# A change to a kernel

A Trainium2 kernel in Tile for eight cores. Each change is traced through the code before it is run; then its result is given, and at the end why.

## The inputs

From the reference program:

~~~python
D_MODEL = 1024
BATCH = 1
SEQ = 256
DEPTH = 2
CHUNK = 64
HEAD_DIM = 64
A_HEADS = 8
A_WIDTH = A_HEADS * HEAD_DIM
A_LEFT_CHUNKS = 8
A_BAND = (A_LEFT_CHUNKS + 1) * CHUNK
REL_CLIP = 256
POOL_WINDOWS = (2, 4, 8, 16)
POOL_GROUPS = 4
POOL_GROUP_DIM = 128
B_WIDTH = POOL_GROUPS * POOL_GROUP_DIM
C_HEADS = 4
C_QK_WIDTH = C_HEADS * 2 * HEAD_DIM
C_V_DIM = 2 * HEAD_DIM
C_WIDTH = C_HEADS * C_V_DIM
Q_BLOCK = 128
ROPE_THETA = 500000.0
ROPE_DIM = HEAD_DIM // 4
N_BRANCH = 3
IN_SIZES = [A_WIDTH] * 3 + [B_WIDTH] + [C_QK_WIDTH] * 2 + [C_WIDTH] + [D_MODEL] * N_BRANCH
D_IN = sum(IN_SIZES)
N_EXPERTS = 64
TOP_K = 8
N_GROUPS = 8
TOPK_GROUPS = 4
EXPERT_DIM = 256
ROUTED_SCALE = 2.5
DISPATCH_BLOCK = 128
DN_ALPHA = (2 * DEPTH) ** 0.25
DN_BETA = (8 * DEPTH) ** -0.25
LN_EPS = 1e-5
RMS_EPS = 1e-5
kernel_name = "hybrid_chunk_causal_moe_trunk"
_drawn_inputs = setup_float32
def setup_float32(seed: int = 0) -> dict:
    key = jax.random.key(0)
    ks = jax.random.split(key, 24)
    L, D, E, F = DEPTH, D_MODEL, N_EXPERTS, EXPERT_DIM
    def nrm(k, shape, scale):
        return jax.random.normal(k, shape, jnp.float32) * scale
    return {
        "x": nrm(ks[0], (BATCH, SEQ, D), 1.0),
        "w_in": nrm(ks[1], (L, D, D_IN), D ** -0.5),
        "rel_bias": nrm(ks[2], (L, A_HEADS, 2 * REL_CLIP + 1), 0.2),
        "pool_w": nrm(ks[3], (L, POOL_GROUPS, POOL_GROUP_DIM, POOL_GROUP_DIM), POOL_GROUP_DIM ** -0.5),
        "pool_scale": 1.0 + nrm(ks[4], (L, B_WIDTH), 0.05),
        "lambda_q1": nrm(ks[5], (L, HEAD_DIM), 0.1),
        "lambda_k1": nrm(ks[6], (L, HEAD_DIM), 0.1),
        "lambda_q2": nrm(ks[7], (L, HEAD_DIM), 0.1),
        "lambda_k2": nrm(ks[8], (L, HEAD_DIM), 0.1),
        "subln_g": 1.0 + nrm(ks[9], (L, C_V_DIM), 0.05),
        "w_branch_a": nrm(ks[10], (L, A_WIDTH, D), A_WIDTH ** -0.5),
        "w_branch_b": nrm(ks[11], (L, B_WIDTH, D), B_WIDTH ** -0.5),
        "w_branch_c": nrm(ks[12], (L, C_WIDTH, D), C_WIDTH ** -0.5),
        "w_out": nrm(ks[13], (L, D, D), D ** -0.5 * DN_BETA),
        "ln1_g": 1.0 + nrm(ks[14], (L, D), 0.05),
        "ln1_b": nrm(ks[15], (L, D), 0.02),
        "router_w": nrm(ks[16], (L, D, E), D ** -0.5),
        "router_bias": nrm(ks[17], (L, E), 0.01),
        "expert_w_gate_up": nrm(ks[18], (L, E, D, 2 * F), D ** -0.5),
        "expert_w_down": nrm(ks[19], (L, E, F, D), F ** -0.5 * DN_BETA),
        "shared_w_gate_up": nrm(ks[20], (L, D, 2 * F), D ** -0.5),
        "shared_w_down": nrm(ks[21], (L, F, D), F ** -0.5 * DN_BETA),
        "ln2_g": 1.0 + nrm(ks[22], (L, D), 0.05),
        "ln2_b": nrm(ks[23], (L, D), 0.02),
    }
def setup_float32(seed=0):
    import zlib
    import numpy as np
    out = dict(_drawn_inputs(seed))
    spreads = {}
    factors = {}
    for name, (base, spread) in spreads.items():
        noise = np.random.default_rng([zlib.crc32(name.encode()), seed]).standard_normal(out[name].shape)
        drawn = base * np.exp(spread * noise) if base else spread * noise
        out[name] = __import__('jax').numpy.asarray(drawn.astype(out[name].dtype))
    for name, factor in factors.items():
        out[name] = (out[name] * factor).astype(out[name].dtype)
    return out
def setup_inputs():
    return {k: jnp.asarray(v).astype(jnp.bfloat16) for k, v in setup_float32(0).items()}
~~~

## The kernel

This version passes the check below. Parts that the changes do not touch are left out, as marked.

~~~python
import numpy as np
import concourse.bass as bass
from concourse import mybir
BF = mybir.dt.bfloat16
F16 = mybir.dt.float16
F32 = mybir.dt.float32
ALU = mybir.AluOpType
ACT = mybir.ActivationFunctionType
AX = mybir.AxisListType
ALL = ("core_a", "core_b", "hbm")
GROUPS = [list(range(8))]
ALPHA = 4 ** 0.25
NEG = -60000.0
def input_shard_spec():
    return {
        "rel_bias": (None, ALL, None),
        "pool_w": (None, ("core_a", "core_b"), None, "hbm"),
        "pool_scale": (None, ALL),
        "w_branch_a": (None, None, ALL),
        "w_branch_b": (None, None, ALL),
        "w_branch_c": (None, None, ALL),
        "expert_w_gate_up": (None, ALL, None, None),
        "expert_w_down": (None, ALL, None, None),
        "shared_w_down": (None, ALL, None),
    }
def _tables():
    p = np.arange(128)
    ident = np.eye(128)
    perm = np.zeros((128, 128))
    cos = np.ones((128, 256))
# ... lines 31 to 52 left out
    iota = np.ones((128, 1)) * (np.arange(64) + 1)[None, :]
    common = np.concatenate([ident, perm, cos, sin, mrow, q2, blk, sel4, tri, np.ones((128, 128)), iota], 1)
    t = np.arange(256)
    per = []
    for r in range(8):
# ... lines 58 to 65 left out
        per.append(np.concatenate([cos[:, q], sin[:, q], mask, m], 1))
    return common.astype(np.float16), np.stack(per).astype(np.float16)
def kernel(tc, ins, outs):
    import contextlib
    with contextlib.ExitStack() as st:
        st.enter_context(tc.manual_schedule())
        _Kernel(tc, ins, outs, st).run()
class _Kernel:
    def __init__(self, tc, ins, outs, st):
        self.tc, self.ins, self.outs, self.nc = tc, ins, outs, tc.nc
        self.pool = st.enter_context(tc.sbuf_pool(name="sb", bufs=1))
        self.wp = st.enter_context(tc.sbuf_pool(name="wp", bufs=1))
        self.ep = st.enter_context(tc.sbuf_pool(name="ep", bufs=8))
        self.wk = st.enter_context(tc.sbuf_pool(name="wk", bufs=1))
        self.psum = st.enter_context(tc.psum_pool(name="ps", bufs=8))
        self.hist = []
        self.gate = None
    def bank(self, name, dt=F32):
        return self.psum.tile([128, 512 if dt == F32 else 1024], dt, tag="b", name=name)
    def after(self, inst, prev, why):
        self.tc.add_manual_dep(inst, prev.name, mybir.DependencyInfo(mybir.DependencyClass.Sync, mybir.DependencyReason.DATA), reason=why)
    def load(self, out, in_, depth=3):
        d = self.nc.sync.dma_start(out=out, in_=in_).ins
        if self.gate is not None:
            self.after(d, self.gate, "exchange first")
            self.gate = None
        if depth and len(self.hist) >= depth:
            self.after(d, self.hist[-depth], "few weight loads in flight")
        self.hist.append(d)
    def load_wz(self, l, depth):
        wz = self.wp.tile([128, 8, 1088], BF, name="wz", tag="wz")
        src = self.ins["w_in"][l].rearrange("(k p) c -> p k c", p=128)
        pid, hd = self.pid, self.hd
        for base, mul, w, o in (
            (2560, hd * 128, 128, 256), (2048, hd * 128, 128, 128),
            (0, pid * 64, 64, 0), (512, pid * 64, 64, 64),
            (3072, hd * 128, 128, 448), (1024, pid * 64, 64, 384), (1536, hd * 128, 128, 576),
            (3584, pid * 128, 128, 704), (4608, pid * 128, 128, 832), (5632, pid * 128, 128, 960),
        ):
            self.load(wz[:, :, o:o + w], src[:, :, bass.ds(mul + base, w)], depth)
        return wz
    def load_mixer_a(self, l, depth):
        wp, ins, load = self.wp, self.ins, self.load
        d = {}
        G = d["G"] = wp.tile([128, 2, 256], BF, name="G", tag="G")
        rb = ins["rel_bias"][l, 0]
        for i in range(2):
            load(G[:, i, :], bass.AP(tensor=rb.tensor, offset=rb.offset + 1 + 128 * i, ap=[[1, 128], [1, 256]]), depth)
        pw = d["pw"] = wp.tile([128, 64], BF, name="pw", tag="pw")
        load(pw[:], ins["pool_w"][l, 0], depth)
        psc = d["psc"] = wp.tile([128, 1], BF, name="psc", tag="psc")
        load(psc[64:128, :], ins["pool_scale"][l].rearrange("(d o) -> d o", o=1), depth)
        sg = d["sg"] = wp.tile([128, 1], BF, name="sg", tag="sg")
        load(sg[:], ins["subln_g"][l].rearrange("(d o) -> d o", o=1), depth)
        return d
    def load_mixer_b(self, l, d, depth):
        wp, ins, load = self.wp, self.ins, self.load
        wab = d["wab"] = wp.tile([128, 8, 128], BF, name="wab", tag="wab")
        wc = d["wc"] = wp.tile([128, 4, 128], BF, name="wc", tag="wc")
        load(wab[0:64], ins["w_branch_a"][l].rearrange("(r p) c -> p r c", p=64), depth)
        load(wab[64:128], ins["w_branch_b"][l].rearrange("(r p) c -> p r c", p=64), depth)
        load(wc[:], ins["w_branch_c"][l].rearrange("(r p) c -> p r c", p=128), depth)
    def load_wo(self, l, d, part, depth):
        if part == 0:
            d["wo"] = self.wp.tile([128, 8, 1024], BF, name="wo", tag="wo")
        s = self.ins["w_out"][l].rearrange("(r p) c -> p r c", p=128)
        self.load(d["wo"][:, 2 * part:2 * part + 2, :], s[:, 2 * part:2 * part + 2, :], depth)
    def load_router(self, l, d, depth):
        wp, ins, load = self.wp, self.ins, self.load
        rw = d["rw"] = wp.tile([128, 8, 64], BF, name="rw", tag="rw")
        load(rw[:], ins["router_w"][l].rearrange("(k p) c -> p k c", p=128), depth)
        rbb = d["rbb"] = wp.tile([32, 64], BF, name="rbb", tag="rbb")
        load(rbb[:], ins["router_bias"][l].partition_broadcast(32), depth)
    def load_shared(self, l, d, depth):
        wp, ins, load = self.wp, self.ins, self.load
        wsg = d["wsg"] = wp.tile([128, 8, 64], BF, name="wsg", tag="wsg")
        ssrc = ins["shared_w_gate_up"][l].rearrange("(k p) c -> p k c", p=128)
        for u in range(2):
            load(wsg[:, :, 32 * u:32 * u + 32], ssrc[:, :, bass.ds(self.pid * 32 + 256 * u, 32)], depth)
        wsd = d["wsd"] = wp.tile([32, 1024], BF, name="wsd", tag="wsd")
        load(wsd[:], ins["shared_w_down"][l], depth)
    def load_expert(self, l, e, depth=3):
        gu = self.ep.tile([128, 8, 512], BF, name="gu", tag="gu")
        s = self.ins["expert_w_gate_up"][l, e].rearrange("(k p) c -> p k c", p=128)
        for h in range(2):
            self.load(gu[:, 4 * h:4 * h + 4, :], s[:, 4 * h:4 * h + 4, :], depth)
        dn = self.ep.tile([128, 2, 1024], BF, name="dn", tag="dn")
        self.load(dn[:], self.ins["expert_w_down"][l, e].rearrange("(k p) c -> p k c", p=128), depth)
        return gu, dn
    def layer_norm(self, t32, l, which, outs):
        nc, wk, V, mm = self.nc, self.wk, self.nc.vector, self.nc.tensor.matmul
        st6 = wk.tile([128, 6], F32, name="st6", tag="st6")
        V.bn_stats(st6[:], t32[:])
        mv = wk.tile([128, 2], F32, name="mv", tag="mv")
# ... lines 160 to 163 left out
        tot = wk.tile([128, 2], F32, name="tot", tag="tot")
        V.tensor_copy(tot[:], pm[:, 0:2])
        nvar = wk.tile([128, 1], F32, name="nvar", tag="nvar")
        V.scalar_tensor_tensor(out=nvar[:], in0=tot[:, 0:1], scalar=tot[:, 0:1], in1=tot[:, 1:2], op0=ALU.mult, op1=ALU.subtract)
        rstd = wk.tile([128, 1], F32, name="rstd", tag="rstd")
        V.tensor_scalar(out=rstd[:], in0=nvar[:], scalar1=-1.0, scalar2=1e-5, op0=ALU.mult, op1=ALU.add)
        nc.gpsimd.tensor_tensor(out=rstd[:], in0=rstd[:], in1=self.mhalf[:], op=ALU.pow)
        u = wk.tile([128, 256], F32, name="u", tag="u")
        V.scalar_tensor_tensor(out=u[:], in0=t32[:], scalar=tot[:, 0:1], in1=self.lnb[:, l, 2 * which, :], op0=ALU.subtract, op1=ALU.mult)
        for o in outs:
            V.scalar_tensor_tensor(out=o[:], in0=u[:], scalar=rstd[:], in1=self.lnb[:, l, 2 * which + 1, :], op0=ALU.mult, op1=ALU.add)
    def collective(self, outs, sems=1):
        return self.tc.collective(replica_groups=GROUPS, shared_outs=outs, sems=sems)
    def run(self):
        nc, tc, ins, pool, wk, bank = self.nc, self.tc, self.ins, self.pool, self.wk, self.bank
        V, S, mm = nc.vector, nc.scalar, nc.tensor.matmul
        pid = self.pid = nc.partition_id()
        half = self.half = pid % 2
        self.hd = pid // 2
        import ml_dtypes
        common, per = _tables()
        common_d = nc.inline_tensor(common, name="common_tab")
        per_d = nc.inline_tensor(per, name="per_tab")
        identb_d = nc.inline_tensor(np.eye(128).astype(ml_dtypes.bfloat16), name="identb_tab")
        n1 = 128 + 128 + 256 + 256 + 192
        xf = ins["x"][0]
        xin = [wk.tile([128, 1024], BF, name=f"xin{i}", tag="ysl", bufs=2) for i in range(2)]
        identb = pool.tile([128, 128], BF, name="identb")
        tab = pool.tile([128, common.shape[1]], F16, name="tab")
        ptab = pool.tile([128, per.shape[2]], F16, name="ptab")
        xres0 = pool.tile([128, 256], BF, name="xres0")
        lamin = pool.tile([128, 4, 2, 64], BF, name="lamin")
        lnp = wk.tile([4, 2, 4, 256], BF, name="lnp", tag="ysb")
        S.dma_start(out=identb[:], in_=identb_d[:, :])
        nc.sync.dma_start(out=xin[0][:], in_=xf[0:128, :])
        S.dma_start(out=xin[1][:], in_=xf[128:256, :])
        S.dma_start(out=tab[:, 0:n1], in_=common_d[:, 0:n1])
        wz = self.load_wz(0, 0)
        nc.sync.dma_start(out=ptab[:], in_=per_d[bass.ds(pid, 1)].rearrange("o p c -> (o p) c"))
        mix = self.load_mixer_a(0, 0)
        for n, k in enumerate(("lambda_q1", "lambda_k1", "lambda_q2", "lambda_k2")):
            nc.sync.dma_start(out=lamin[:, n].rearrange("p l d -> p (l d)"), in_=ins[k].rearrange("l d -> (l d)").partition_broadcast(128))
        nc.sync.dma_start(out=tab[:, n1:], in_=common_d[:, n1:])
        self.load_mixer_b(0, mix, 0)
        for n, k in enumerate(("ln1_g", "ln1_b", "ln2_g", "ln2_b")):
            nc.sync.dma_start(out=lnp[:, :, n, :], in_=ins[k].rearrange("l (j f) -> j l f", j=4))
        for j in range(4):
            nc.sync.dma_start(out=xres0[32 * j:32 * j + 32, :], in_=xf[bass.ds(pid * 32, 32), j * 256:(j + 1) * 256])
        for part in range(4):
            self.load_wo(0, mix, part, 3)
        self.load_router(0, mix, 3)
        self.load_shared(0, mix, 3)
        experts = [self.load_expert(0, e) for e in range(8)]
        o = 0
        cut = {}
        for nm, w in (("ident", 128), ("perm", 128), ("cos", 256), ("sin", 256), ("mrow", 192), ("q2", 128), ("blk", 128), ("sel4", 128), ("tri", 128), ("ones", 128), ("iota", 64)):
            cut[nm] = tab[:, o:o + w]
            o += w
        ident = cut["ident"]
        cosq, sinq, maskc, mg = ptab[:, 0:128], ptab[:, 128:256], ptab[:, 256:512], ptab[:, 512:1024]
        mhalf = self.mhalf = pool.tile([128, 1], F32, name="mhalf")
        V.memset(mhalf[:], -0.5)
        xTc = wk.tile([128, 8, 256], BF, name="xT0", tag="xc")
        for i in range(2):
            pt = bank("pt", BF)
            for c in range(8):
                nc.tensor.transpose(pt[:, c * 128:(c + 1) * 128], xin[i][:, c * 128:(c + 1) * 128], identb[:])
            for a in range(2):
                (V.tensor_copy if a else S.copy)(
                    xTc[:, 4 * a:4 * a + 4, 128 * i:128 * i + 128],
                    pt[:, 512 * a:512 * a + 512].rearrange("p (c t) -> p c t", c=4))
        lnb = self.lnb = pool.tile([128, 2, 4, 256], BF, name="lnb")
        lamv = pool.tile([128, 2], F32, name="lamv")
        ident32 = pool.tile([128, 128], F32, name="ident32")
        blk32 = self.blk32 = pool.tile([128, 128], F32, name="blk32")
        sel4b = pool.tile([4, 128], BF, name="sel4b")
        LAM0 = [0.8 - 0.6 * float(np.exp(-0.3 * l)) for l in range(2)]
        def setup_lambda():
            lp = wk.tile([128, 2, 2, 64], F32, name="lp", tag="th", bufs=2)
            V.tensor_mul(lp[:], lamin[:, 0:4:2], lamin[:, 1:4:2])
            ls = pool.tile([128, 2, 2], F32, name="ls")
            V.tensor_reduce(out=ls[:], in_=lp[:], axis=AX.X, op=ALU.add)
            le = pool.tile([128, 2, 2], F32, name="le")
            S.activation(le[:], ls[:], ACT.Exp)
            V.tensor_sub(lamv[:], le[:, 0, :], le[:, 1, :])
            for l in range(2):
                V.tensor_scalar_add(lamv[:, l:l + 1], lamv[:, l:l + 1], LAM0[l])
        def setup_params():
            V.tensor_copy(ident32[:], ident)
            V.tensor_copy(blk32[:], cut["blk"])
            V.tensor_copy(sel4b[:], cut["sel4"][0:4, :])
            for l in range(2):
                for a in range(2):
                    pb = bank("pb")
                    mm(pb[:], lhsT=sel4b[:], rhs=lnp[:, l, 2 * a:2 * a + 2, :], start=True, stop=True)
                    S.copy(lnb[:, l, 2 * a:2 * a + 2, :].rearrange("p a f -> p (a f)"), pb[:])
        slot_q = lambda c: (c % 2) * 4 + c // 2
        xres = xres0
        xT = None
        for l in range(2):
            if l == 0:
                moving = lambda c: xTc[:, c, :]
                mine_q = lambda c: xTc[:, c, bass.ds(half * 128, 128)]
                r3 = lambda ap: ap
            else:
                moving = lambda c: xT[:, :, slot_q(c), :]
                mine_q = lambda c: xT[:, bass.ds(half * 4, 4), slot_q(c), :]
                r3 = lambda ap: ap.rearrange("p (r t) -> p r t", t=32)
                xTc = wk.tile([128, 8, 256], F16, name="xTc", tag="xc")
                for a in range(2):
                    (V.tensor_copy if a else nc.gpsimd.tensor_copy)(xTc[:].rearrange("p (j a) (r t) -> p a r j t", a=2, r=8)[:, a], xT[:, :, 4 * a:4 * a + 4, :])
            Y = wk.tile([128, 8, 384], F16, name="Y", tag="rx", bufs=2)
            with self.collective([Y[:]]) as cc:
                mt = wk.tile([128, 4096], F16, name="mt", tag="mt")
# ... lines 278 to 281 left out
                msg = wk.tile([128, 384], F16, name="msg", tag="msg")
                bkc, bq, bqk = bank("bkc"), bank("bq"), bank("bqk")
                for k in range(8):
                    mm(r3(bkc[:, 0:256]), lhsT=wz[:, k, 256:384], rhs=moving(k), start=k == 0, stop=k == 7)
                for k in range(8):
                    mm(r3(bq[:, 0:128]), lhsT=wz[:, k, 128:256], rhs=mine_q(k), start=k == 0, stop=k == 7)
                kc = wk.tile([128, 256], F16, name="kc", tag="kc")
                S.copy(kc[:], bkc[:, 0:256])
                qc = wk.tile([128, 128], F16, name="qc", tag="qc")
                S.mul(qc[:], bq[:, 0:128], 0.125)
                for k in range(8):
                    mm(r3(bqk[:, 0:256]), lhsT=wz[:, k, 0:128], rhs=moving(k), start=k == 0, stop=k == 7)
                mm(bkc[:, 256:512], lhsT=cut["perm"], rhs=kc[:], start=True, stop=True)
                mm(bq[:, 128:256], lhsT=cut["perm"], rhs=qc[:], start=True, stop=True)
                kr = wk.tile([128, 256], F16, name="kr", tag="kr")
                k1 = wk.tile([128, 256], F16, name="k1", tag="k1")
                qr = wk.tile([128, 128], F16, name="qr", tag="qr")
                q1 = wk.tile([128, 128], F16, name="q1", tag="q1")
                V.tensor_mul(kr[:], kc[:], cut["cos"])
                V.tensor_mul(qr[:], qc[:], cosq)
                qa = wk.tile([64, 256], F16, name="qa", tag="qa")
                S.mul(qa[:], bqk[0:64, 0:256], 0.125)
                ka = wk.tile([64, 256], F16, name="ka", tag="ka")
                S.copy(ka[:], bqk[64:128, 0:256])
                V.tensor_mul(k1[:], bkc[:, 256:512], cut["sin"])
                V.tensor_add(kr[:], kr[:], k1[:])
                V.tensor_mul(q1[:], bq[:, 128:256], sinq)
                V.tensor_add(qr[:], qr[:], q1[:])
                for i in range(2):
                    bv = bank("bv")
                    for k in range(8):
                        mm(bv[:, 0:320], lhsT=xTc[:, k, 128 * i:128 * i + 128], rhs=wz[:, k, 384:704], start=k == 0, stop=k == 7)
                    S.copy(vt[:, i, :], bv[:, 0:320])
                G = mix["G"]
                sC = [bank(f"sC{c}") for c in range(2)]
                for c in range(2):
                    dst = sC[c][:, 0:256]
                    mm(dst, lhsT=qr[64 * c:64 * c + 64, :], rhs=kr[64 * c:64 * c + 64, :], start=True, stop=False)
                    mm(dst, lhsT=ident, rhs=maskc, start=False, stop=True)
                sA = bank("sA")
                for i in range(2):
# ... lines 323 to 325 left out
                    lo = 256 - n
                    mm(dst, lhsT=ident, rhs=G[:, i, lo:256][:, ::-1], start=False, stop=False)
                    mm(sA[:, 256 * i + n - 64:256 * i + n], lhsT=cut["mrow"][0:1, 0:128], rhs=cut["mrow"][0:1, 128:192], start=False, stop=True)
                pmx = bank("pmx")
# ... lines 330 to 333 left out
                nmx = wk.tile([128, 4], F32, name="nmx", tag="nmx")
                sm = wk.tile([128, 4], F32, name="sm", tag="sm")
                rs = wk.tile([128, 4], F32, name="rs", tag="rs")
# ... lines 337 to 345 left out
                at = wk.tile([128, 256], F16, name="at", tag="at")
# ... lines 347 to 350 left out
                mx = wk.tile([128, 256], F16, name="mx", tag="mx")
                S.copy(mx[:], pmx[:, 0:256])
                def gates(b):
                    bg = bank("bg")
                    for k in range(8):
                        mm(r3(bg[:, 0:256]), lhsT=wz[:, k, 704 + 128 * b:832 + 128 * b], rhs=moving(k), start=k == 0, stop=k == 7)
                    return lambda: S.activation(gt[:, b, :], bg[:, 0:256], ACT.Tanh, scale=0.5)
# ... lines 358 to 374 left out
                jk = wk.tile([128, 128], F16, name="jk", tag="jk")
                ms = wk.tile([128, 1], F32, name="ms", tag="ms")
# ... lines 377 to 379 left out
                sg32 = wk.tile([128, 1], F32, name="sg32", tag="sg32")
                V.tensor_scalar_mul(sg32[:], mix["sg"][:], 1.0 - LAM0[l])
                psc32 = wk.tile([128, 1], F32, name="psc32", tag="psc32")
                V.tensor_copy(psc32[64:128, :], mix["psc"][64:128, :])
                V.tensor_scalar_mul(msg[64:128, 0:256], pyb[64:128, 0:256], psc32[64:128, :])
                on = wk.tile([128, 128], F16, name="on", tag="on")
# ... lines 386 to 397 left out
                xa = wk.tile([128, 256], F32, name="xa", tag="xa")
                V.tensor_scalar_mul(xa[:], xres[:], ALPHA)
                cc.wait_inc(cc.sems[0], inc, acquire=[Y[:]])
            M = wk.tile([128, 8, 32], F16, name="M", tag="M", bufs=1)
            with self.collective([M[:]]) as cc:
# ... lines 403 to 412 left out
                mg_ = wk.tile([128, 256], F16, name="mgd", tag="mgd")
                V.tensor_add(mg_[:], ma[:, 0, :], ma[:, 2, :])
                inc = cc.remote_dma_broadcast_einops(M[:], mg_[:], remote_sem=cc.sems[0], rearrange="R p (S t) -> S p R t")
                rw32 = wk.tile([128, 8, 64], F32, name="rw32", tag="rw32")
                nc.gpsimd.tensor_copy(rw32[:], mix["rw"][:])
                cc.wait_inc(cc.sems[0], inc, acquire=[M[:]])
            x1t = wk.tile([128, 2, 1024], F16, name="x1t", tag="rx", bufs=2)
            wtok = wk.tile([128, 2, 8], F16, name="wtok", tag="wtok")
            with self.collective([x1t[:], wtok[:]], sems=2) as cc:
# ... lines 422 to 425 left out
                t1 = wk.tile([128, 256], F32, name="t1", tag="t")
                V.scalar_tensor_tensor(out=t1[:], in0=bh[:, 0:256], scalar=0.5, in1=xa[:], op0=ALU.mult, op1=ALU.add)
                x1 = wk.tile([128, 256], F32, name="x1", tag="x1")
                self.layer_norm(t1, l, 0, [x1])
                x1h = wk.tile([128, 256], F16, name="x1h", tag="x16")
# ... lines 431 to 435 left out
                x32 = wk.tile([128, 256], F32, name="x32", tag="x32")
# ... lines 437 to 443 left out
                sc = wk.tile([32, 64], F32, name="sc", tag="sc")
# ... lines 445 to 447 left out
                ch = wk.tile([32, 64], F32, name="ch", tag="ch")
                V.tensor_add(ch[:], sc[:], mix["rbb"][:])
                g8 = wk.tile([32, 8, 8], F32, name="g8", tag="g8")
                for g in range(8):
                    V.max(out=g8[:, g, :], in_=ch[:, 8 * g:8 * g + 8])
                gs = wk.tile([32, 8], F32, name="gs", tag="gs")
                V.tensor_add(gs[:], g8[:, :, 0], g8[:, :, 1])
                gm = wk.tile([32, 8], F32, name="gm", tag="gm")
                V.max(out=gm[:], in_=gs[:])
                pen = wk.tile([32, 8], F32, name="pen", tag="pen")
                V.tensor_scalar(out=pen[:], in0=gs[:], scalar1=gm[:, 3:4], scalar2=1.0, op0=ALU.is_ge, op1=ALU.subtract)
                mk = wk.tile([32, 64], F32, name="mk", tag="mk")
                V.scalar_tensor_tensor(out=mk[:].rearrange("p (g e) -> p g e", g=8), in0=pen[:].unsqueeze(2).to_broadcast([32, 8, 8]), scalar=1e30,
                                       in1=ch[:].rearrange("p (g e) -> p g e", g=8), op0=ALU.mult, op1=ALU.add)
                t8 = wk.tile([32, 8], F32, name="t8", tag="t8")
                V.max(out=t8[:], in_=mk[:])
                ws = wk.tile([32, 64], F32, name="ws", tag="ws")
                wsum = wk.tile([32, 1], F32, name="wsum", tag="wsum")
                V.scalar_tensor_tensor(out=ws[:], in0=mk[:], scalar=t8[:, 7:8], in1=sc[:], op0=ALU.is_ge, op1=ALU.mult, accum_out=wsum[:])
                V.reciprocal(wsum[:], wsum[:])
                w16 = wk.tile([32, 64], F16, name="w16", tag="w16")
                V.tensor_scalar(out=w16[:], in0=ws[:], scalar1=wsum[:], scalar2=1.25, op0=ALU.mult, op1=ALU.mult)
                totw = 0
                for i in range(2):
                    totw += cc.remote_dma_broadcast_einops(wtok[:, i, :], w16[i::2, :], remote_sem=cc.sems[1], rearrange="R t (S e) -> S (R t) e")
                cc.wait_inc(cc.sems[0], tot, acquire=[x1t[:]])
                cc.wait_inc(cc.sems[1], totw, acquire=[wtok[:]])
            yr = wk.tile([128, 8, 256], F16, name="yr", tag="rx", bufs=2)
            with self.collective([yr[:]]) as cc:
                xTs = wk.tile([128, 8, 2, 128], F16, name="xTs", tag="xc")
                for i in range(2):
                    pt = bank("pt", F16)
                    for c in range(8):
                        nc.tensor.transpose(pt[:, c * 128:(c + 1) * 128], x1t[:, i, c * 128:(c + 1) * 128], ident)
                    S.copy(xTs[:, :, i, :], pt[:].rearrange("p (c t) -> p c t", c=8))
                mov1 = lambda c: xTs[:, c].rearrange("p i t -> p (i t)")
                msk = wk.tile([128, 2, 8], F16, name="msk", tag="msk")
                V.tensor_single_scalar(out=msk[:], in_=wtok[:], scalar=0.0, op=ALU.is_gt)
                w32 = wk.tile([128, 2, 8], F32, name="w32", tag="w32")
                nc.gpsimd.tensor_copy(w32[:], wtok[:])
                bp = bank("bp")
                mm(bp[:, 0:8], lhsT=cut["tri"], rhs=msk[:, 0, :], start=True, stop=True)
# ... lines 490 to 493 left out
                posm = wk.tile([128, 2, 8], F32, name="posm", tag="posm")
# ... lines 495 to 497 left out
                for c in range(8):
                    mm(bs[0:64, 0:256], lhsT=mix["wsg"][:, c, :], rhs=mov1(c), start=c == 0, stop=c == 7)
                sels, selws, xgs, ups, ysls = {}, {}, {}, {}, {}
                mo = wk.tile([128, 4096], F16, name="mo", tag="mt")
                def sel_stage(p):
                    sel = mo[:, 2048 + 256 * p:2304 + 256 * p].rearrange("p (i s) -> p i s", i=2)
                    for i in range(2):
                        for q in range(2):
                            e = 2 * p + q
                            V.tensor_scalar(out=sel[:, i, 64 * q:64 * q + 64], in0=cut["iota"], scalar1=posm[:, i, e:e + 1], scalar2=None, op0=ALU.is_equal)
                    sels[p] = sel
                def selw_stage(p):
                    sel = mo[:, 3072 + 256 * p:3328 + 256 * p].rearrange("p (i s) -> p i s", i=2)
                    for i in range(2):
                        for q in range(2):
                            e = 2 * p + q
                            nc.gpsimd.tensor_scalar(out=sel[:, i, 64 * q:64 * q + 64], in0=sels[p][:, i, 64 * q:64 * q + 64], scalar1=w32[:, i, e:e + 1], scalar2=None, op0=ALU.mult)
                    selws[p] = sel
                def gather_stage(p):
                    xg = mo[:, 1024 * (p % 2):1024 * (p % 2) + 1024].rearrange("p (c s) -> p c s", c=8)
                    for h in range(2):
                        bx = bank("bx")
                        for c in range(4):
                            for i in range(2):
                                mm(bx[:, 128 * c:128 * c + 128], lhsT=x1t[:, i, (4 * h + c) * 128:(4 * h + c + 1) * 128], rhs=sels[p][:, i, :], start=i == 0, stop=i == 1)
                        (V.tensor_copy if h else S.copy)(xg[:, 4 * h:4 * h + 4, :].rearrange("p c s -> p (c s)"), bx[:])
                    xgs[p] = xg
                def up_stage(p):
                    bh_ = bank("bgu")
                    for q in range(2):
                        gu = experts[2 * p + q][0]
                        for f in range(4):
                            o = 256 * (f // 2) + 128 * q + 64 * (f % 2)
                            for c in range(8):
                                mm(bh_[:, o:o + 64], lhsT=gu[:, c, 128 * f:128 * f + 128], rhs=xgs[p][:, c, 64 * q:64 * q + 64], start=c == 0, stop=c == 7)
                    th = wk.tile([128, 256], F32, name="th", tag="th", bufs=2)
                    S.activation(th[:], bh_[:, 0:256], ACT.Tanh, scale=0.5)
                    V.scalar_tensor_tensor(out=th[:], in0=th[:], scalar=1.0, in1=bh_[:, 0:256], op0=ALU.add, op1=ALU.mult)
                    ht = wk.tile([128, 2, 2, 64], F16, name="ht", tag="ht", bufs=2)
                    V.tensor_mul(ht[:].rearrange("p q f s -> p (q f s)"), th[:], bh_[:, 256:512])
                    ups[p] = ht
                def down_stage(p):
                    ht = ups[p]
                    ysl = wk.tile([128, 1024], F16, name="ysl", tag="ysl", bufs=2)
                    for n in range(2):
                        by = bank("by")
                        for f in range(2):
                            for q in range(2):
                                mm(by[64 * q:64 * q + 64, :], lhsT=ht[:, q, f, :], rhs=experts[2 * p + q][1][:, f, 512 * n:512 * n + 512], start=f == 0, stop=f == 1, tile_position=(0, 64 * q))
                        (S.copy if n else V.tensor_copy)(ysl[:, 512 * n:512 * n + 512], by[:])
                    ysls[p] = ysl
                def scatter_stage(p):
                    for i in range(2):
                        for n in range(2):
                            mm(yb[2 * i + n][:], lhsT=swt[:, p, i, :], rhs=ysls[p][:, 512 * n:512 * n + 512], start=False, stop=p == 3)
                sel_stage(0)
                mxc = wk.tile([128, 1], F32, name="mxc", tag="mxc")
                V.tensor_reduce(out=mxc[:], in_=bp[:, 16:24], axis=AX.X, op=ALU.max)
                mxi = wk.tile([128, 1], mybir.dt.int32, name="mxi", tag="mxi")
                V.tensor_copy(mxi[:], mxc[:])
                ths = wk.tile([32, 256], F32, name="ths", tag="u")
                S.activation(ths[:], bs[0:32, 0:256], ACT.Tanh, scale=0.5)
                us = wk.tile([32, 256], F32, name="us", tag="xa")
                S.mul(us[:], bs[32:64, 0:256], 0.5)
                hs = wk.tile([32, 2, 128], F16, name="hs", tag="hs")
                gather_stage(0)
                sel_stage(1)
                V.scalar_tensor_tensor(out=ths[:], in0=ths[:], scalar=1.0, in1=bs[0:32, 0:256], op0=ALU.add, op1=ALU.mult)
                V.tensor_mul(hs[:].rearrange("p i t -> p (i t)"), ths[:], us[:])
                sel_stage(2)
                sel_stage(3)
                for p in range(4):
                    selw_stage(p)
                for i in range(2):
                    for n in range(2):
                        mm(yb[2 * i + n][:], lhsT=hs[:, i, :], rhs=mix["wsd"][:, 512 * n:512 * n + 512], start=True, stop=False)
                nmax = nc.values_load(mxi[0:1, 0:1], min_val=0, max_val=256)
                with tc.If(nmax > 64):
                    wov = wk.tile([128, 2, 8], F16, name="wov", tag="wov")
                    V.scalar_tensor_tensor(out=wov[:], in0=posm[:], scalar=64.5, in1=w32[:], op0=ALU.is_ge, op1=ALU.mult)
                    for e in range(8):
                        bw = bank("bw")
                        for i in range(2):
                            mm(bw[:, 128 * i:128 * i + 128], lhsT=wov[:, i, e:e + 1].to_broadcast([128, 128]), rhs=ident, start=True, stop=True)
                        wb = wk.tile([128, 256], F16, name="wb", tag="wb")
                        S.copy(wb[:], bw[:, 0:256])
                        for f in range(2):
                            fg = wk.tile([128, 2, 8, 128], BF, name="fg", tag="ysb")
                            fd = wk.tile([128, 1024], BF, name="fd", tag="ysl", bufs=2)
                            for u in range(2):
                                nc.gpsimd.dma_start(out=fg[:, u], in_=ins["expert_w_gate_up"][l, e].rearrange("(k p) c -> p k c", p=128)[:, :, 256 * u + 128 * f:256 * u + 128 * f + 128])
                            nc.gpsimd.dma_start(out=fd[:], in_=ins["expert_w_down"][l, e, 128 * f:128 * f + 128, :])
                            bf = bank("bf")
                            for u in range(2):
                                for c in range(8):
                                    mm(bf[:, 256 * u:256 * u + 256], lhsT=fg[:, u, c, :], rhs=mov1(c), start=c == 0, stop=c == 7)
                            fth = wk.tile([128, 256], F32, name="fth", tag="th", bufs=2)
                            S.activation(fth[:], bf[:, 0:256], ACT.Tanh, scale=0.5)
                            V.scalar_tensor_tensor(out=fth[:], in0=fth[:], scalar=1.0, in1=bf[:, 0:256], op0=ALU.add, op1=ALU.mult)
                            V.tensor_mul(fth[:], fth[:], bf[:, 256:512])
                            fh = wk.tile([128, 256], F16, name="fh", tag="ht", bufs=2)
                            V.tensor_mul(fh[:], fth[:], wb[:])
                            for i in range(2):
                                for n in range(2):
                                    mm(yb[2 * i + n][:], lhsT=fh[:, 128 * i:128 * i + 128], rhs=fd[:, 512 * n:512 * n + 512], start=False, stop=False)
                swt = wk.tile([128, 4, 2, 128], F16, name="swt", tag="swt")
                gather_stage(1)
                up_stage(0)
                bsw = bank("bsw", F16)
                for p in range(4):
                    for i in range(2):
                        nc.tensor.transpose(bsw[:, (2 * p + i) * 128:(2 * p + i + 1) * 128], selws[p][:, i, :], ident)
                S.copy(swt[:].rearrange("p a i t -> p (a i t)"), bsw[:])
                if l == 0:
                    wz = self.load_wz(1, 3)
                    mix_n = self.load_mixer_a(1, 3)
                    self.load_mixer_b(1, mix_n, 3)
                    for part in range(4):
                        self.load_wo(1, mix_n, part, 3)
                    self.load_router(1, mix_n, 3)
                    experts_n = []
                for p in range(4):
                    if p < 3:
                        if p:
                            gather_stage(p + 1)
                        up_stage(p + 1)
                    down_stage(p)
                    if p:
                        scatter_stage(p - 1)
                    if l == 0:
                        experts_n += [self.load_expert(1, 2 * p + q) for q in range(2)]
                scatter_stage(3)
                if l == 0:
                    self.load_shared(1, mix_n, 3)
                ysb = wk.tile([128, 2, 1024], F16, name="ysb", tag="ysb", bufs=1)
                tot = 0
                for i in range(2):
                    for n in range(2):
                        (S.copy if n else V.tensor_copy)(ysb[:, i, 512 * n:512 * n + 512], yb[2 * i + n][:])
                    tot += cc.remote_dma_broadcast_einops(yr[64 * i:64 * i + 64], ysb[:, i, :], remote_sem=cc.sems[0],
                                                          rearrange="R (S t) (j f) -> S (j t) R f", sizes=dict(t=16, j=4))
                V.tensor_scalar_mul(x1[:], x1[:], ALPHA)
                cc.wait_inc(cc.sems[0], tot, acquire=[yr[:]])
            last = l == 1
            rx = wk.tile([128, 8, 256], BF if last else F16, name="xT", tag="rx", bufs=2)
            with self.collective([rx[:]]) as cc:
# ... lines 644 to 646 left out
                t2 = wk.tile([128, 256], F32, name="t2", tag="t")
                V.tensor_add(t2[:], x1[:], bt[:, 0:256])
                if not last:
                    x2 = wk.tile([128, 256], F32, name="x2", tag="x2")
                    x2h = wk.tile([128, 256], F16, name="x2h", tag="x16")
                    self.layer_norm(t2, l, 1, [x2h, x2])
                    pt = bank("ptx", F16)
                    for a in range(2):
                        nc.tensor.transpose(pt[:, a * 128:(a + 1) * 128], x2h[:, a * 128:(a + 1) * 128], ident)
                    xm = wk.tile([128, 256], F16, name="xm", tag="x32")
                    S.copy(xm[:], pt[:, 0:256])
                    inc = cc.remote_dma_broadcast_einops(rx[:], xm[:], remote_sem=cc.sems[0], repeat="R p f -> S p R f")
                    cc.wait_inc(cc.sems[0], inc, acquire=[rx[:]])
                    xT = rx[:].rearrange("p r (c t) -> p r c t", c=8)
                    xres, mix, experts = x2, mix_n, experts_n
                else:
                    xo = wk.tile([128, 256], BF, name="xo", tag="x16")
                    self.layer_norm(t2, l, 1, [xo])
                    inc = cc.remote_dma_broadcast_einops(rx[:], xo[:], remote_sem=cc.sems[0], repeat="R p f -> S p R f")
                    cc.wait_inc(cc.sems[0], inc, acquire=[rx[:]])
                    of = self.outs[0][0].rearrange("(r t) d -> t r d", t=32)
                    for j in range(4):
                        (nc.sync if j % 2 else S).dma_start(out=of[:, :, 256 * j:256 * j + 256], in_=rx[32 * j:32 * j + 32])
~~~

## The check

Each version is built for the chip and then run in the instruction-level simulator with its race detector on. The run must end, and the outputs must be finite and agree with the reference within bounds. A version can fail by a data race, a semaphore race, a deadlock, NaN or inf, wrong values, a read of memory that it has not written, or a refusal by the build. The simulator fills memory that was never written with NaN and refuses most reads of bytes that still belong to an earlier tile. Tile gives a tile its slot at its first write; tiles of one tag take their slots in the order in which the code first writes them, while other ready work may be reordered; a deadlock over slots is found when the kernel is built. The race detector takes semaphore waits and drains, with what follows from them, as order. Queue order serves between TensorE's matmuls and transposes, except in the row-tile case below; on another engine it does not order a compute instruction's write after an earlier compute instruction's read, whatever the distance. It also counts as data races, when nothing orders them, two engines on one PSUM bank and 32-partition quadrant, reads included; two matmuls from different row tiles of one tiling mode into one bank and quadrant; and two Pool instructions in which different Q7 cores both read or both write the same 16 partitions, the cores being counted from each operand's start partition. A wait on an engine's compute instruction covers its earlier compute instructions. Most reads of SBUF or PSUM bytes last written under another tensor's name are refused, padding included.

## Change 1, to the kernel above

~~~diff
--- before.py
+++ after.py
@@ -80,11 +80,12 @@
         self.psum = st.enter_context(tc.psum_pool(name="ps", bufs=8))
         self.hist = []
         self.gate = None
+        self.turn = 0
     def bank(self, name, dt=F32):
         return self.psum.tile([128, 512 if dt == F32 else 1024], dt, tag="b", name=name)
     def after(self, inst, prev, why):
         self.tc.add_manual_dep(inst, prev.name, mybir.DependencyInfo(mybir.DependencyClass.Sync, mybir.DependencyReason.DATA), reason=why)
-    def load(self, out, in_, depth=3):
+    def load(self, out, in_, depth=2):
         d = self.nc.sync.dma_start(out=out, in_=in_).ins
         if self.gate is not None:
             self.after(d, self.gate, "exchange first")
@@ -96,14 +97,13 @@
         wz = self.wp.tile([128, 8, 1088], BF, name="wz", tag="wz")
         src = self.ins["w_in"][l].rearrange("(k p) c -> p k c", p=128)
         pid, hd = self.pid, self.hd
-        for base, mul, w, o in (
-            (2560, hd * 128, 128, 256), (2048, hd * 128, 128, 128),
-            (0, pid * 64, 64, 0), (512, pid * 64, 64, 64),
-            (3072, hd * 128, 128, 448), (1024, pid * 64, 64, 384), (1536, hd * 128, 128, 576),
-            (3584, pid * 128, 128, 704), (4608, pid * 128, 128, 832), (5632, pid * 128, 128, 960),
-        ):
-            self.load(wz[:, :, o:o + w], src[:, :, bass.ds(mul + base, w)], depth)
-        return wz
+        def part(cols):
+            for base, mul, w, o in cols:
+                self.load(wz[:, :, o:o + w], src[:, :, bass.ds(mul + base, w)], depth)
+        part(((2560, hd * 128, 128, 256), (2048, hd * 128, 128, 128),
+              (0, pid * 64, 64, 0), (512, pid * 64, 64, 64),
+              (3072, hd * 128, 128, 448), (1024, pid * 64, 64, 384), (1536, hd * 128, 128, 576)))
+        return wz, lambda: part(((3584, pid * 128, 128, 704), (4608, pid * 128, 128, 832), (5632, pid * 128, 128, 960)))
     def load_mixer_a(self, l, depth):
         wp, ins, load = self.wp, self.ins, self.load
         d = {}
@@ -144,7 +144,7 @@
             load(wsg[:, :, 32 * u:32 * u + 32], ssrc[:, :, bass.ds(self.pid * 32 + 256 * u, 32)], depth)
         wsd = d["wsd"] = wp.tile([32, 1024], BF, name="wsd", tag="wsd")
         load(wsd[:], ins["shared_w_down"][l], depth)
-    def load_expert(self, l, e, depth=3):
+    def load_expert(self, l, e, depth=2):
         gu = self.ep.tile([128, 8, 512], BF, name="gu", tag="gu")
         s = self.ins["expert_w_gate_up"][l, e].rearrange("(k p) c -> p k c", p=128)
         for h in range(2):
@@ -173,7 +173,8 @@
         for o in outs:
             V.scalar_tensor_tensor(out=o[:], in0=u[:], scalar=rstd[:], in1=self.lnb[:, l, 2 * which + 1, :], op0=ALU.mult, op1=ALU.add)
     def collective(self, outs, sems=1):
-        return self.tc.collective(replica_groups=GROUPS, shared_outs=outs, sems=sems)
+        self.turn = 1 - self.turn
+        return self.tc.collective(replica_groups=GROUPS, shared_outs=outs, sems=sems, stream=self.turn)
     def run(self):
         nc, tc, ins, pool, wk, bank = self.nc, self.tc, self.ins, self.pool, self.wk, self.bank
         V, S, mm = nc.vector, nc.scalar, nc.tensor.matmul
@@ -198,11 +199,12 @@
         nc.sync.dma_start(out=xin[0][:], in_=xf[0:128, :])
         S.dma_start(out=xin[1][:], in_=xf[128:256, :])
         S.dma_start(out=tab[:, 0:n1], in_=common_d[:, 0:n1])
-        wz = self.load_wz(0, 0)
-        nc.sync.dma_start(out=ptab[:], in_=per_d[bass.ds(pid, 1)].rearrange("o p c -> (o p) c"))
+        S.dma_start(out=ptab[:], in_=per_d[bass.ds(pid, 1)].rearrange("o p c -> (o p) c"))
+        wz, more = self.load_wz(0, 0)
         mix = self.load_mixer_a(0, 0)
         for n, k in enumerate(("lambda_q1", "lambda_k1", "lambda_q2", "lambda_k2")):
             nc.sync.dma_start(out=lamin[:, n].rearrange("p l d -> p (l d)"), in_=ins[k].rearrange("l d -> (l d)").partition_broadcast(128))
+        more()
         nc.sync.dma_start(out=tab[:, n1:], in_=common_d[:, n1:])
         self.load_mixer_b(0, mix, 0)
         for n, k in enumerate(("ln1_g", "ln1_b", "ln2_g", "ln2_b")):
@@ -210,9 +212,9 @@
         for j in range(4):
             nc.sync.dma_start(out=xres0[32 * j:32 * j + 32, :], in_=xf[bass.ds(pid * 32, 32), j * 256:(j + 1) * 256])
         for part in range(4):
-            self.load_wo(0, mix, part, 3)
-        self.load_router(0, mix, 3)
-        self.load_shared(0, mix, 3)
+            self.load_wo(0, mix, part, 2)
+        self.load_router(0, mix, 2)
+        self.load_shared(0, mix, 2)
         experts = [self.load_expert(0, e) for e in range(8)]
         o = 0
         cut = {}
@@ -571,6 +573,33 @@
                 for i in range(2):
                     for n in range(2):
                         mm(yb[2 * i + n][:], lhsT=hs[:, i, :], rhs=mix["wsd"][:, 512 * n:512 * n + 512], start=True, stop=False)
+                swt = wk.tile([128, 4, 2, 128], F16, name="swt", tag="swt")
+                gather_stage(1)
+                up_stage(0)
+                bsw = bank("bsw", F16)
+                for p in range(4):
+                    for i in range(2):
+                        nc.tensor.transpose(bsw[:, (2 * p + i) * 128:(2 * p + i + 1) * 128], selws[p][:, i, :], ident)
+                S.copy(swt[:].rearrange("p a i t -> p (a i t)"), bsw[:])
+                if l == 0:
+                    wz, more = self.load_wz(1, 2)
+                    more()
+                    mix_n = self.load_mixer_a(1, 2)
+                    self.load_mixer_b(1, mix_n, 2)
+                    for part in range(4):
+                        self.load_wo(1, mix_n, part, 2)
+                    self.load_router(1, mix_n, 2)
+                    experts_n = []
+                for p in range(4):
+                    if p < 3:
+                        if p:
+                            gather_stage(p + 1)
+                        up_stage(p + 1)
+                    down_stage(p)
+                    if p:
+                        scatter_stage(p - 1)
+                    if l == 0:
+                        experts_n += [self.load_expert(1, 2 * p + q) for q in range(2)]
                 nmax = nc.values_load(mxi[0:1, 0:1], min_val=0, max_val=256)
                 with tc.If(nmax > 64):
                     wov = wk.tile([128, 2, 8], F16, name="wov", tag="wov")
@@ -583,7 +612,7 @@
                         S.copy(wb[:], bw[:, 0:256])
                         for f in range(2):
                             fg = wk.tile([128, 2, 8, 128], BF, name="fg", tag="ysb")
-                            fd = wk.tile([128, 1024], BF, name="fd", tag="ysl", bufs=2)
+                            fd = wk.tile([128, 1024], BF, name="fd", tag="rw32")
                             for u in range(2):
                                 nc.gpsimd.dma_start(out=fg[:, u], in_=ins["expert_w_gate_up"][l, e].rearrange("(k p) c -> p k c", p=128)[:, :, 256 * u + 128 * f:256 * u + 128 * f + 128])
                             nc.gpsimd.dma_start(out=fd[:], in_=ins["expert_w_down"][l, e, 128 * f:128 * f + 128, :])
@@ -600,35 +629,9 @@
                             for i in range(2):
                                 for n in range(2):
                                     mm(yb[2 * i + n][:], lhsT=fh[:, 128 * i:128 * i + 128], rhs=fd[:, 512 * n:512 * n + 512], start=False, stop=False)
-                swt = wk.tile([128, 4, 2, 128], F16, name="swt", tag="swt")
-                gather_stage(1)
-                up_stage(0)
-                bsw = bank("bsw", F16)
-                for p in range(4):
-                    for i in range(2):
-                        nc.tensor.transpose(bsw[:, (2 * p + i) * 128:(2 * p + i + 1) * 128], selws[p][:, i, :], ident)
-                S.copy(swt[:].rearrange("p a i t -> p (a i t)"), bsw[:])
-                if l == 0:
-                    wz = self.load_wz(1, 3)
-                    mix_n = self.load_mixer_a(1, 3)
-                    self.load_mixer_b(1, mix_n, 3)
-                    for part in range(4):
-                        self.load_wo(1, mix_n, part, 3)
-                    self.load_router(1, mix_n, 3)
-                    experts_n = []
-                for p in range(4):
-                    if p < 3:
-                        if p:
-                            gather_stage(p + 1)
-                        up_stage(p + 1)
-                    down_stage(p)
-                    if p:
-                        scatter_stage(p - 1)
-                    if l == 0:
-                        experts_n += [self.load_expert(1, 2 * p + q) for q in range(2)]
                 scatter_stage(3)
                 if l == 0:
-                    self.load_shared(1, mix_n, 3)
+                    self.load_shared(1, mix_n, 2)
                 ysb = wk.tile([128, 2, 1024], F16, name="ysb", tag="ysb", bufs=1)
                 tot = 0
                 for i in range(2):
@@ -666,4 +669,4 @@
                     cc.wait_inc(cc.sems[0], inc, acquire=[rx[:]])
                     of = self.outs[0][0].rearrange("(r t) d -> t r d", t=32)
                     for j in range(4):
-                        (nc.sync if j % 2 else S).dma_start(out=of[:, :, 256 * j:256 * j + 256], in_=rx[32 * j:32 * j + 32])
+                        (nc.sync, S, nc.gpsimd, nc.sync)[j].dma_start(out=of[:, :, 256 * j:256 * j + 256], in_=rx[32 * j:32 * j + 32])
~~~

### Trace

1. Diff walk.
 - `turn` is added; `load` and `load_expert` default depth goes 3→2.
 - `load_wz` is split: seven column parts run at once, three gate parts run through the returned closure.
 - `collective` passes `stream=self.turn`, alternating 1, 0, 1, ….
 - The `ptab` DMA moves from SP to ACT, and `more()` is called after the lambda loads.
 - Explicit depths go 3→2.
 - `swt`, `gather_stage(1)`, `up_stage(0)`, `bsw`, the layer-1 loads and the p loop move ahead of `values_load` and the `If`.
 - `fd` moves from tag `ysl` to `rw32`.
 - The four output DMAs go to SP, ACT, Pool, SP.

2. Depth 2. `self.after(d, self.hist[-depth], ...)` makes a load wait for the load two places back. For the first load with depth 2, `load_wo(0, mix, 0, 2)`, `hist` already holds 10 + 5 + 3 = 18 entries (wz, mixer a with G twice plus pw, psc and sg, mixer b). `hist[-2]` is the second-last mixer load, issued earlier. Every edge points backwards, so no cycle comes from it. The `gate` assignments printed are both `None`, so on the printed lines no load waits on it.

3. `load_wz` columns. Parts 1 to 7 fill 256:384, 128:256, 0:64, 64:128, 448:576, 384:448 and 576:704, so 0:704 is covered. The closure fills 704:832, 832:960 and 960:1088. Are the last three written before `gates` reads `wz[:, k, 704 + 128 * b:...]`? For layer 0, `more()` stands in the preamble; for layer 1 it directly follows `load_wz(1, 2)`. All 1088 columns are therefore written under the name wz before any read. `gates` takes `wz` at call time, and its printed definition belongs to the mixer part of the layer, ahead of the rebinding.

4. `ptab` on ACT. It is a plain f16 to f16 copy, and a DMA from the ACT queue is HWDGE, which is legal without a cast. The offset `bass.ds(pid, 1)` is a bass expression, which is lowered for the issuing engine. The readers `cosq`, `sinq`, `maskc` and `mg` depend on the tile and so wait on this DMA's semaphore wherever it is issued.

5. `stream=self.turn`. There are five collectives per layer, so layer 0 has turns 1,0,1,0,1 and layer 1 has 0,1,0,1,0. Could the next exchange land in a buffer still being read? The tag `rx` has two slots: Y in slot 0, x1t in 1, yr in 0, xT in 1, layer-1 Y in 0. A peer may write only after the owner's readiness for `shared_outs`, and each slot's release depends on its readers. For yr over Y, Y's readers precede M's broadcast, which every core awaits through `cc.wait_inc(cc.sems[0], inc, acquire=[M[:]])`. Each `with` ends on such a wait for its own semaphores. How the builder handles two streams internally is not printed; nothing visible lets two increments meet one wait.

6. The moved p loop, slots of `ysl` (two). `down_stage(0)` takes slot A, `down_stage(1)` B, `down_stage(2)` A after `scatter_stage(0)`, which the p=1 trip issues. At p=2 `scatter_stage(1)` follows `down_stage(2)`; at p=3 `down_stage(3)` takes B after `scatter_stage(1)`, then `scatter_stage(2)` runs. At the `If`, ysls[3] in B is live, awaiting `scatter_stage(3)` afterwards. Would `fd` overrun it? `fd` now has `tag="rw32"`, so no `ysl` slot is demanded inside the block.

7. `fd` under `rw32`. rw32 is 8·64·4 = 2048 bytes per partition; fd is 1024·2 = 2048. The tag does not grow. rw32 belongs to the router, whose result `wtok` was already exchanged, so its readers come earlier. Within the block, fd of trip (e=0, f=1) waits for the four matmuls of trip (0, 0); the last is (7, 1). In layer 1, `nc.gpsimd.tensor_copy(rw32[:], ...)` rewrites the whole tile after those readers. fd itself is filled whole by its DMA before `rhs=fd[...]`.

8. The other tiles in the block. `fg` uses `ysb`, 4096 bytes, whose next tenant `ysb` is still written after the `If`. `fth` takes `th` and `fh` takes `ht`, two slots each; ups[3] is last read by `down_stage(3)`, before the block, so both are free to rotate. `mov1` reads xTs, tag `xc`, whose next writer is layer 1's `xTc`. `w32`, `posm`, `x1t` and `mxi` have single tags not rewritten until the next layer.

9. PSUM. The `yb` accumulators occupy four banks opened by `start=True, stop=False` with hs, before everything moved. Scatter 0 to 2 add with `start=False`; the block adds with `start=False, stop=False`; `scatter_stage(3)` closes with `stop=p == 3`. The Trainium skill's PSUM page says flag-less matmuls accumulate where the bit is set and that `first_mm`, like a transpose of 2-byte elements, clears bits, over its own bank; `bw`, `bf`, `bx`, `bgu`, `by` and `bsw` are written in banks other than yb's. Changing the order of the additions only alters fp32 rounding. Do the four remaining banks suffice? `gather_stage` needs two, `up_stage` one, `by` two in turn, each freed by reads that do not need later work. `bp` and `bs` finish their reads with `mxc` and `hs`, before the loop. The block's `bw` and `bf` come when only finished `by` banks are pending.

10. Does the move make a loop of waits? SP must now issue all layer-1 loads but `load_shared(1, ...)` before it reaches `values_load` and the `If`. An expert pair p waits in `ep` for `up_stage(p)` and `down_stage(p)`, both placed before the `If`, at or before that trip. PE, ACT and DVE need nothing from SP's layer-1 loads there; they need layer-0 expert loads, issued in the preamble. `load_shared(1, ...)` stays after the block and needs wsd and wsg, read earlier. No wait reaches forward.

11. `swt`. `selws[p]` comes from `selw_stage` on Pool, all four called before the moved code; the transposes go f16 into an f16 bank with an f16 identity, eight blocks of 128 filling 1024 columns. One `S.copy` fills swt's 1024 columns, before `scatter_stage(0)` reads it. `sels` are all made before `gather_stage(1)`. Every definition precedes its use.

12. Output DMAs. `rx` for the last layer is BF and its 256 columns by 8 sources are landed by `cc.wait_inc(..., acquire=[rx[:]])`. The tuple gives j=2 to Pool: partitions 64:96, output columns 512:768, disjoint from the others. SWDGE stores from SBUF to DRAM are allowed, and nothing rewrites rx.

13. Weighing. The riskiest new access is `fd` written between `down_stage(3)` and `scatter_stage(3)`; `tag="rw32"` closes it. The largest residue is the `stream` argument, whose builder handling is unseen, followed by PSUM slot turnover with left-out lines 490–497. No certain or possible fault is found on the printed lines, so a pass is forecast.

Verdict before the run: it passes the check (chance of passing: 77 in 100).

### Result

The version passed the check.

## Why change 1 passed

A near version deadlocked:

~~~text
concourse.bass_interp.DeadlockException: Deadlock detected!
Tile fd_1229 (needed by I-1220, BassTileConditionalBlock from kernel.py::604) is waiting for a slot of tag 'ysl' of pool 'wk' (bufs=2); only 1 of that tag's slots is held (by ysl_1179), but this control-flow block can't start until as many are free as its body uses.
If the tiles on a line above must be live at the same time, raise bufs= for their tag or give some of them another tag.
Core 0, ins I-1775, InstMatmult from kernel.py::554 deadlocked waiting for instruction I-1771, InstMatmult from kernel.py::631 to start in instruction I-1775
[cut]
~~~

From that version to this one:

~~~diff
--- before.py
+++ after.py
@@ -613,5 +613,5 @@
                         for f in range(2):
                             fg = wk.tile([128, 2, 8, 128], BF, name="fg", tag="ysb")
-                            fd = wk.tile([128, 1024], BF, name="fd", tag="ysl", bufs=2)
+                            fd = wk.tile([128, 1024], BF, name="fd", tag="rw32")
                             for u in range(2):
                                 nc.gpsimd.dma_start(out=fg[:, u], in_=ins["expert_w_gate_up"][l, e].rearrange("(k p) c -> p k c", p=128)[:, :, 256 * u + 128 * f:256 * u + 128 * f + 128])
~~~

The change moves the expert loop in front of `with tc.If(nmax > 64):`, so the block now opens while a `ysl` tile is still live: `ysls[3]`, written in `down_stage(3)`, has its last reader in `scatter_stage(3)`, which stands after the block. That is where it could most easily have broken. The line that keeps it right is `fd = wk.tile([128, 1024], BF, name="fd", tag="rw32")`. The earlier tenant of that tag, the router's `rw32`, serves the routing that produces `wtok`, ahead of the block, and nothing printed after that reads it, so its slot can be free when the block starts.

The near version differs only in that line: `fd` had `tag="ysl", bufs=2`. Its message says that one of the tag's slots is held by `ysl_1179` and that the block cannot start until as many are free as its body uses. The other of the two slots was free and the block still could not start, so its body, which writes `fd` again and again, uses both. The holder is the tile of `down_stage(3)`, the only `ysl` tile with a reader after the block; it is released only by `scatter_stage(3)`, whose accumulation into `yb` comes after the block's own. The wait then closes on itself. In the kernel before the change the same tag was safe because the block ran before any `down_stage` of its layer.

On a chip. No chip run of this version is shown, and a pass in the simulator leaves that open.

The trace in hindsight. The forecast was right. Steps 6 and 7 decided it: `ysls[3]` live across the block, and `fd` under `rw32`, 8·64·4 = 2048 bytes against 1024·2 = 2048.

Step 6 asked whether `fd` would "overrun" the live slot; the near version shows a build deadlock. Step 5 has a false step: "Each `with` ends on such a wait" is wrong, since `cc.wait_inc` by default executes nothing; the later accesses of the acquired buffers wait for the count. Step 8's "single tags not rewritten until the next layer" is wrong for x1t: its tag `rx` is shared with Y, yr and xT, and xT takes x1t's slot in the same layer, as step 5 itself says.

The pass settles, for the simulator, the doubts about `stream=` and PSUM turnover. Step 9 leaned on left-out lines, and step 5 on unseen builder behaviour.

To carry over. When work is moved ahead of a Tile `If`, list the tiles that are live across the block and compare their tags with those its body allocates: the block starts only when all the slots that the tiles allocated in its body use are free.
